# Completion semaphores for the split input-projection weight loads (w_mla and w_qk halves) in the raw-Bass hybrid GLA/MLA/MoE kernel

A Trainium2 kernel in raw Bass, reviewed for correctness before it was run.

## The reference

~~~python
import jax, jax.numpy as jnp
from jax import lax
import numpy as np
D_MODEL = 1024
BATCH = 1
SEQ = 128
DEPTH = 1
DEC_BATCH = 1
DEC_SEQ = 256
PAST_LEN = 128
GRID_W = 64
EPS = 1e-6
GLA_HEADS = 4
GLA_DK = 64
GLA_DV = 128
GLA_GATE_RANK = 16
GLA_GATE_NORM = 16.0
GLA_CHUNK = 32
GLA_KEY_W = GLA_HEADS * GLA_DK
GLA_VAL_W = GLA_HEADS * GLA_DV
MLA_HEADS = 4
Q_LORA = 256
KV_LORA = 128
NOPE_DIM = 64
ROPE_DIM = 32
V_DIM = 128
QK_DIM = NOPE_DIM + ROPE_DIM
MLA_OUT_W = MLA_HEADS * V_DIM
ROPE_THETA = 10000.0
ATTN_BLOCK = 128
MIX_W = GLA_VAL_W + MLA_OUT_W
IN_WIDTHS = (GLA_KEY_W, GLA_KEY_W, GLA_VAL_W, GLA_VAL_W, GLA_GATE_RANK, GLA_GATE_RANK, Q_LORA, KV_LORA, ROPE_DIM)
D_IN = sum(IN_WIDTHS)
N_EXPERTS = 64
TOP_K = 8
N_GROUPS = 8
TOPK_GROUPS = 4
D_EXPERT = 256
ROUTED_SCALE = 2.5
MOE_BLOCK = 128
kernel_name = 'hybrid_gla_mla_moe_diffusion_step'
def rmsnorm(x, g):
    xf = x.astype(jnp.float32)
    xf = xf * lax.rsqrt(jnp.mean(xf * xf, axis=-1, keepdims=True) + EPS)
    return xf.astype(x.dtype) * g
def to_heads(x, n_heads):
    b, l, w = x.shape
    return x.reshape(b, l, n_heads, w // n_heads).transpose(0, 2, 1, 3)
def grid_positions(length):
    rows = length // GRID_W
    r = jnp.repeat(jnp.arange(rows, dtype=jnp.float32), GRID_W)
    col = jnp.tile(jnp.arange(GRID_W, dtype=jnp.float32), rows)
    return r, col
def rope1d(x, pos):
    half = x.shape[-1] // 2
    inv_freq = ROPE_THETA ** (-jnp.arange(half, dtype=jnp.float32) / half)
    ang = (pos[:, None] * inv_freq[None, :])[:, None, :]
    cos, sin = jnp.cos(ang).astype(x.dtype), jnp.sin(ang).astype(x.dtype)
    x1, x2 = x[..., :half], x[..., half:]
    return jnp.concatenate([x1 * cos - x2 * sin, x1 * sin + x2 * cos], axis=-1)
def axial_rope(x, rows, cols):
    nope, rot = x[..., :NOPE_DIM], x[..., NOPE_DIM:]
    a = ROPE_DIM // 2
    rot = jnp.concatenate([rope1d(rot[..., :a], rows), rope1d(rot[..., a:], cols)], axis=-1)
    return jnp.concatenate([nope, rot], axis=-1)
def gla_chunked(q, k, v, logg, s0):
    b_, h_, l_, dk = q.shape
    dv = v.shape[-1]
    n = l_ // GLA_CHUNK
    qc = q.reshape(b_, h_, n, GLA_CHUNK, dk)
    kc = k.reshape(b_, h_, n, GLA_CHUNK, dk)
    vc = v.reshape(b_, h_, n, GLA_CHUNK, dv)
    cum = jnp.cumsum(logg.astype(jnp.float32).reshape(b_, h_, n, GLA_CHUNK, dk), axis=3)
    causal = jnp.tril(jnp.ones((GLA_CHUNK, GLA_CHUNK), dtype=bool))[:, :, None]
    rel = cum[:, :, :, :, None, :] - cum[:, :, :, None, :, :]
    decay = jnp.exp(jnp.where(causal, rel, -jnp.inf))
    attn = jnp.einsum('bhnijd,bhnjd->bhnij', qc[:, :, :, :, None, :] * decay, kc)
    o_intra = jnp.einsum('bhnij,bhnjv->bhniv', attn, vc)
    cum_last = cum[:, :, :, -1:, :]
    u = jnp.einsum('bhncd,bhncv->bhndv', kc * jnp.exp(cum_last - cum), vc).astype(jnp.float32)
    chunk_decay = jnp.exp(cum_last[:, :, :, 0, :])
    def step(s, inp):
        dec, upd = inp
        return dec[..., None] * s + upd, s
    s_final, s_enter = lax.scan(step, s0.astype(jnp.float32),
                                (jnp.moveaxis(chunk_decay, 2, 0), jnp.moveaxis(u, 2, 0)))
    s_enter = jnp.moveaxis(s_enter, 0, 2)
    o_inter = jnp.einsum('bhncd,bhndv->bhncv', qc * jnp.exp(cum), s_enter)
    o = (o_intra + o_inter).reshape(b_, h_, l_, dv)
    return o.astype(v.dtype), s_final.astype(v.dtype)
def mla_keys_values(ckv_n, krope, lp):
    b_, l_, _ = ckv_n.shape
    kv = (ckv_n @ lp['w_ukv']).reshape(b_, l_, MLA_HEADS, NOPE_DIM + V_DIM)
    k_rope = jnp.broadcast_to(krope[:, :, None, :], (b_, l_, MLA_HEADS, ROPE_DIM))
    k = rmsnorm(jnp.concatenate([kv[..., :NOPE_DIM], k_rope], axis=-1), lp['g_qk_k'])
    return k, kv[..., NOPE_DIM:]
def block_attention(q, k, v):
    b_, l_, h_, dk = q.shape
    nb = l_ // ATTN_BLOCK
    qb = (q * dk ** -0.5).reshape(b_, nb, ATTN_BLOCK, h_, dk).transpose(1, 0, 3, 2, 4)
    def one_block(qblk):
        s = jnp.einsum('bhqd,bkhd->bhqk', qblk, k).astype(jnp.float32)
        p = jax.nn.softmax(s, axis=-1).astype(v.dtype)
        return jnp.einsum('bhqk,bkhd->bqhd', p, v)
    o = lax.map(one_block, qb)
    return o.transpose(1, 0, 2, 3, 4).reshape(b_, l_, h_, v.shape[-1])
def token_mixers(h, lp, s0_f, s0_b, ctx_ckv, ctx_krope):
    b_, l_, _ = h.shape
    split_idx = np.cumsum(IN_WIDTHS)[:-1].tolist()
    q_g, k_g, v_g, g_g, lr_f, lr_b, cq, ckv, krope = jnp.split(h @ lp['w_in'], split_idx, axis=-1)
    q_g = to_heads(q_g, GLA_HEADS) * GLA_DK ** -0.5
    k_g = to_heads(k_g, GLA_HEADS)
    v_g = to_heads(v_g, GLA_HEADS)
    logg_f = to_heads(jax.nn.log_sigmoid((lr_f @ lp['w_gk_fwd'] + lp['b_gk_fwd']).astype(jnp.float32)) / GLA_GATE_NORM, GLA_HEADS)
    logg_b = to_heads(jax.nn.log_sigmoid((lr_b @ lp['w_gk_bwd'] + lp['b_gk_bwd']).astype(jnp.float32)) / GLA_GATE_NORM, GLA_HEADS)
    o_f, s_f = gla_chunked(q_g, k_g, v_g, logg_f, s0_f)
    flip = lambda t: jnp.flip(t, axis=2)
    o_b, s_b = gla_chunked(flip(q_g), flip(k_g), flip(v_g), flip(logg_b), s0_b)
    o_g = (o_f + flip(o_b)).transpose(0, 2, 1, 3)
    o_g = rmsnorm(o_g, lp['g_gla_out']) * jax.nn.silu(g_g.reshape(b_, l_, GLA_HEADS, GLA_DV))
    ckv_n = rmsnorm(ckv, lp['g_kv_lora'])
    q_m = (rmsnorm(cq, lp['g_q_lora']) @ lp['w_uq']).reshape(b_, l_, MLA_HEADS, QK_DIM)
    q_m = rmsnorm(q_m, lp['g_qk_q'])
    k_m, v_m = mla_keys_values(ckv_n, krope, lp)
    if ctx_ckv is not None:
        rows, cols = grid_positions(l_)
        q_m = axial_rope(q_m, rows, cols)
        k_m = axial_rope(k_m, rows, cols)
        k_c, v_c = mla_keys_values(ctx_ckv, ctx_krope, lp)
        k_m = jnp.concatenate([k_m, k_c], axis=1)
        v_m = jnp.concatenate([v_m, v_c], axis=1)
    o_m = block_attention(q_m, k_m, v_m)
    mixed = jnp.concatenate([o_g.reshape(b_, l_, GLA_VAL_W), o_m.reshape(b_, l_, MLA_OUT_W)], axis=-1)
    return mixed @ lp['w_out'], s_f, s_b, ckv_n, krope
def moe(h, lp):
    b_, l_, d = h.shape
    t = h.reshape(-1, d)
    n_tok = t.shape[0]
    scores = jax.nn.sigmoid((t @ lp['w_router']).astype(jnp.float32))
    sel = scores + lp['b_router'].astype(jnp.float32)
    grp_score = lax.top_k(sel.reshape(n_tok, N_GROUPS, N_EXPERTS // N_GROUPS), 2)[0].sum(-1)
    _, top_g = lax.top_k(grp_score, TOPK_GROUPS)
    g_mask = jax.nn.one_hot(top_g, N_GROUPS, dtype=jnp.float32).sum(-2) > 0
    e_mask = jnp.repeat(g_mask, N_EXPERTS // N_GROUPS, axis=-1)
    _, top_e = lax.top_k(jnp.where(e_mask, sel, -jnp.inf), TOP_K)
    w = jnp.take_along_axis(scores, top_e, axis=-1)
    w = w / jnp.sum(w, axis=-1, keepdims=True) * ROUTED_SCALE
    gates = jnp.sum(jax.nn.one_hot(top_e, N_EXPERTS, dtype=jnp.float32) * w[..., None], axis=-2)
    nb = n_tok // MOE_BLOCK
    def block(args):
        tb, gb = args
        a = jax.nn.silu(jnp.einsum('td,edf->tef', tb, lp['w_exp_gate'])) * jnp.einsum('td,edf->tef', tb, lp['w_exp_up'])
        a = a * gb[:, :, None].astype(a.dtype)
        return jnp.einsum('tef,efd->td', a, lp['w_exp_down'])
    routed = lax.map(block, (t.reshape(nb, MOE_BLOCK, d), gates.reshape(nb, MOE_BLOCK, N_EXPERTS))).reshape(n_tok, d)
    shared = (jax.nn.silu(t @ lp['w_sh_gate']) * (t @ lp['w_sh_up'])) @ lp['w_sh_down']
    return (routed + shared).reshape(b_, l_, d)
def adaln_layer(x, mod, lp, s0_f, s0_b, ctx_ckv, ctx_krope):
    sh1, sc1, gt1, sh2, sc2, gt2 = jnp.split(mod, 6, axis=-1)
    h = rmsnorm(x, lp['g_norm1']) * (1 + sc1) + sh1
    mix, s_f, s_b, ckv_n, krope = token_mixers(h, lp, s0_f, s0_b, ctx_ckv, ctx_krope)
    x = x + gt1 * mix
    h = rmsnorm(x, lp['g_norm2']) * (1 + sc2) + sh2
    x = x + gt2 * moe(h, lp)
    return x, s_f, s_b, ckv_n, krope
def setup_inputs(seed: int = 0) -> dict:
    key = jax.random.key(seed)
    ks = iter(jax.random.split(key, 40))
    nrm = lambda shape, scale: jax.random.normal(next(ks), shape, jnp.float32) * scale
    gain = lambda shape: 1.0 + nrm(shape, 0.02)
    D, L = D_MODEL, DEPTH
    return {
        'x_prompt': nrm((BATCH, SEQ, D), 1.0),
        'x_sample': nrm((DEC_BATCH, DEC_SEQ, D), 1.0),
        'c': nrm((DEC_BATCH, D), 1.0),
        'state_gla_fwd': nrm((DEC_BATCH, L, GLA_HEADS, GLA_DK, GLA_DV), 0.5),
        'state_gla_bwd': nrm((DEC_BATCH, L, GLA_HEADS, GLA_DK, GLA_DV), 0.5),
        'cache_mla_ckv': nrm((DEC_BATCH, L, PAST_LEN, KV_LORA), 1.0),
        'cache_mla_krope': nrm((DEC_BATCH, L, PAST_LEN, ROPE_DIM), 1.0),
        'c_ctx': nrm((D,), 1.0),
        'w_ada': nrm((L, D, 6 * D), 0.5 * D ** -0.5),
        'b_ada': nrm((L, 6 * D), 0.02),
        'g_norm1': gain((L, D)),
        'g_norm2': gain((L, D)),
        'w_in': nrm((L, D, D_IN), D ** -0.5),
        'w_gk_fwd': nrm((L, GLA_GATE_RANK, GLA_KEY_W), GLA_GATE_RANK ** -0.5),
        'b_gk_fwd': nrm((L, GLA_KEY_W), 0.1),
        'w_gk_bwd': nrm((L, GLA_GATE_RANK, GLA_KEY_W), GLA_GATE_RANK ** -0.5),
        'b_gk_bwd': nrm((L, GLA_KEY_W), 0.1),
        'g_gla_out': gain((L, GLA_DV)),
        'g_q_lora': gain((L, Q_LORA)),
        'w_uq': nrm((L, Q_LORA, MLA_HEADS * QK_DIM), Q_LORA ** -0.5),
        'g_kv_lora': gain((L, KV_LORA)),
        'w_ukv': nrm((L, KV_LORA, MLA_HEADS * (NOPE_DIM + V_DIM)), KV_LORA ** -0.5),
        'g_qk_q': gain((L, QK_DIM)),
        'g_qk_k': gain((L, QK_DIM)),
        'w_out': nrm((L, MIX_W, D), MIX_W ** -0.5),
        'w_router': nrm((L, D, N_EXPERTS), D ** -0.5),
        'b_router': nrm((L, N_EXPERTS), 0.01),
        'w_exp_gate': nrm((L, N_EXPERTS, D, D_EXPERT), D ** -0.5),
        'w_exp_up': nrm((L, N_EXPERTS, D, D_EXPERT), D ** -0.5),
        'w_exp_down': nrm((L, N_EXPERTS, D_EXPERT, D), D_EXPERT ** -0.5),
        'w_sh_gate': nrm((L, D, D_EXPERT), D ** -0.5),
        'w_sh_up': nrm((L, D, D_EXPERT), D ** -0.5),
        'w_sh_down': nrm((L, D_EXPERT, D), D_EXPERT ** -0.5),
    }
def reference(x_prompt, x_sample, c, state_gla_fwd, state_gla_bwd, cache_mla_ckv, cache_mla_krope,
              c_ctx, w_ada, b_ada, g_norm1, g_norm2, w_in, w_gk_fwd, b_gk_fwd, w_gk_bwd, b_gk_bwd,
              g_gla_out, g_q_lora, w_uq, g_kv_lora, w_ukv, g_qk_q, g_qk_k, w_out,
              w_router, b_router, w_exp_gate, w_exp_up, w_exp_down, w_sh_gate, w_sh_up, w_sh_down):
    xp, xs = x_prompt, x_sample
    new_f, new_b, new_ckv, new_kr = [], [], [], []
    for l in range(DEPTH):
        lp = {'g_norm1': g_norm1[l], 'g_norm2': g_norm2[l], 'w_in': w_in[l],
              'w_gk_fwd': w_gk_fwd[l], 'b_gk_fwd': b_gk_fwd[l], 'w_gk_bwd': w_gk_bwd[l], 'b_gk_bwd': b_gk_bwd[l],
              'g_gla_out': g_gla_out[l], 'g_q_lora': g_q_lora[l], 'w_uq': w_uq[l],
              'g_kv_lora': g_kv_lora[l], 'w_ukv': w_ukv[l], 'g_qk_q': g_qk_q[l], 'g_qk_k': g_qk_k[l],
              'w_out': w_out[l], 'w_router': w_router[l], 'b_router': b_router[l],
              'w_exp_gate': w_exp_gate[l], 'w_exp_up': w_exp_up[l], 'w_exp_down': w_exp_down[l],
              'w_sh_gate': w_sh_gate[l], 'w_sh_up': w_sh_up[l], 'w_sh_down': w_sh_down[l]}
        mod_ctx = (jax.nn.silu(c_ctx) @ w_ada[l] + b_ada[l])[None, None, :]
        mod_lat = (jax.nn.silu(c) @ w_ada[l] + b_ada[l])[:, None, :]
        zeros = jnp.zeros((xp.shape[0], GLA_HEADS, GLA_DK, GLA_DV), jnp.float32)
        xp, s_f, s_b, ckv_n, kr = adaln_layer(xp, mod_ctx, lp, zeros, zeros, None, None)
        new_f.append(s_f)
        new_b.append(s_b)
        new_ckv.append(ckv_n)
        new_kr.append(kr)
        xs, _, _, _, _ = adaln_layer(xs, mod_lat, lp, state_gla_fwd[:, l], state_gla_bwd[:, l],
                                     cache_mla_ckv[:, l], cache_mla_krope[:, l])
    return (xp, xs, jnp.stack(new_f, axis=1), jnp.stack(new_b, axis=1),
            jnp.stack(new_ckv, axis=1), jnp.stack(new_kr, axis=1))
_drawn_inputs = setup_inputs
def setup_inputs(seed=0):
    import zlib
    import numpy as np
    out = dict(_drawn_inputs(seed))
    spreads = {}
    factors = {'state_gla_fwd': 8.0,
     'state_gla_bwd': 6.768,
     'cache_mla_krope': 3.385,
     'g_gla_out': 12.898,
     'g_q_lora': 8.0,
     'g_kv_lora': 2.964,
     'g_qk_q': 8.0,
     'g_qk_k': 8.0,
     'g_norm2': 4.325}
    for name, (base, spread) in spreads.items():
        noise = np.random.default_rng([zlib.crc32(name.encode()), seed]).standard_normal(out[name].shape)
        drawn = base * np.exp(spread * noise) if base else spread * noise
        out[name] = __import__('jax').numpy.asarray(drawn.astype(out[name].dtype))
    for name, factor in factors.items():
        out[name] = (out[name] * factor).astype(out[name].dtype)
    return out
~~~

## The kernel before

This version failed with a semaphore race:

~~~text
SemaphoreRace: PE (I-565) waits for semaphore $103 w_mla_in >= 16, which can be met by SP (I-161) (incremented it to 16) and also by SP (I-179) (incremented it to 32): on hardware the wait may pass after either.
~~~

Parts that the change does not touch are left out, as marked.

~~~python
from contextlib import ExitStack
import numpy as np
import concourse.bass as bass
from concourse import mybir
F32 = mybir.dt.float32
F32R = mybir.dt.float32r
BF16 = mybir.dt.bfloat16
I32 = mybir.dt.int32
ALU = mybir.AluOpType
ACT = mybir.ActivationFunctionType
AX = mybir.AxisListType
P = 128
D = 1024
NC = D // P
NT = 3
TOK = NT * P
EPS = 1e-6
GH, GDK, GDV = 4, 64, 128
MH, NOPE, ROPE, VD = 4, 64, 32, 128
QK = NOPE + ROPE
QL, KL = 256, 128
NE, NG, TOPG, TOPK, DE = 64, 8, 4, 8, 256
SCALE_OUT = 2.5
GATE_NORM = 16.0
GRID_W = 64
THETA = 10000.0
SLOT = 64
QTR = 32
QPU = P // QTR
PAIR = 2 * P
WIDE = 14
NMAIN = NE // 2
NOVER = 56
NUNIT = NMAIN + NOVER // 2
UNITS = NUNIT + 2
NJOB = NE + NOVER
QMAIN, QOVER = NMAIN * QPU, 2 * NOVER
GCOL = 2 * QPU + 2
# ... lines 39 to 70 left out
CW = {}
# ... lines 72 to 78 left out
CONST_W = _o
KEEP = ("ident", "strict", "ones", "slot")
LATE = ("token", "mine", "number", "over", "percol", "minus", "rankof", "qoff", "step", "four")
KEEP_W, LATE_W = (sum(CW[_n][1] for _n in _k) for _k in (KEEP, LATE))
RW = {}
# ... lines 84 to 87 left out
ROW_W = _o
RT_W = 3072
KB = 1024
def rows_pc(w, n):
    return w.rearrange("(p c) n -> p c n", c=NC)
def build(nc, A, O):
    ctx = ExitStack()
    with ctx:
# ... lines 96 to 98 left out
        def sem(name):
            return ctx.enter_context(nc.semaphore(name))
# ... lines 101 to 122 left out
        cols = at("cols", 92.75, [P, 80])
        w_mla = at("w_mla", 94, [P, NC, 448])
        w_qk = at("w_qk", 108, [P, NC, 512])
        w_v = at("w_v", 124, [P, NC, 512])
        w_g = at("w_g", 140, [P, NC, 512])
# ... lines 128 to 134 left out
        state1 = at("state1", 120, [P, 4, 2, GDV])
        ada1 = at("ada1", 156, [P, NC, 2, 512])
        ada2 = [at("ada2a", 156, [P, 2 * D]), at("ada2b", 179, [P, 2 * D])]
        w_uq = at("w_uq", 164, [P, 2, MH * QK])
        w_ukv = at("w_ukv", 167, [P, MH * (NOPE + VD)])
        modrow = at("modrow", 171, [P, 2, 512])
        g2m = at("g2m", 175, [P, 512])
        v_sb = at("v_sb", 187, [P, NT, GH * GDV])
        g_sb = at("g_sb", 193, [P, NT, GH * GDV])
        qkT = at("qkT", 199, [P, 4, TOK])
        stateP = at("stateP", 199, [P, 2, 2, GH, GDV])
        mod1 = at("mod1", 34, [P, 2, 256])
        sq = at("sq", 42, [P, D])
        sq2 = at("sq2", 34, [P, 4 * MH * QK])
        osq = at("osq", 20, [P, GH * GDV])
        ident, strict, ones = (keep[:, k * P:(k + 1) * P] for k in range(3))
        slotrow = keep[:, 3 * P:3 * P + PAIR]
        TCW, o = {}, 0
        for n, (_, w) in CW.items():
            if n not in KEEP + LATE:
                TCW[n] = (o, w)
                o += w
        def tc(n):
            return tconst[:, TCW[n][0]:TCW[n][0] + TCW[n][1]]
        def row(n):
            return rows[:, RW[n][0]:RW[n][0] + RW[n][1]]
        small_used = [0]
        def sm(*shape):
            n = int(np.prod(shape))
            a = small[:, small_used[0]:small_used[0] + n]
            small_used[0] += n
            if len(shape) == 2:
                a = a.rearrange("p (a b) -> p a b", b=shape[1])
            if len(shape) == 3:
                a = a.rearrange("p (a b c) -> p a b c", b=shape[1], c=shape[2])
            return a
        ccol = cols[:, 0:16].rearrange("p (s c) -> p s c", s=2)
        g1col = cols[:, 16:24]
        bcol = cols[:, 24:40].rearrange("p (j c) -> p j c", j=2)
        gkcol = cols[:, 40:44]
        silu_c = sm(NC, 2)
        cexp = sm(2, NC)
        ss1 = sm(NT)
        v1 = sm(NT)
        r1 = sm(NT)
        t1 = sm(NT)
        modc = sm(2 * NC, 2)
        scale1 = sm(NC, 2)
        wgk = at("wgk", 5.5, [32, 2, 2, P])
        lrT = at("lrT", 7.5, [32, TOK])
        lrM = at("lrM", 4.875, [P, NT, 32])
        ss2, v2, r2, t2 = sm(2, NT), sm(2, NT), sm(2, NT), sm(2, NT)
        ssk, vk, rk, tk = sm(4, MH), sm(4, MH), sm(4, MH), sm(4, MH)
        ssq, vq, rq, tq = sm(NT, MH), sm(NT, MH), sm(NT, MH), sm(NT, MH)
        sso, vo, ro, to = sm(NT, MH), sm(NT, MH), sm(NT, MH), sm(NT, MH)
        nmax, psum_p, rden = sm(NT, MH), sm(NT, MH), sm(NT, MH)
        gsm = sm(3, 12)
        gex = sm(3, 12)
        gtot = sm(2, NT)
        gqs = at("gqs", 9.0, [P, QK])
        ps = ctx.enter_context(nc.psum_tensor("ps", [P, 8, 512], F32))
        names = ("consts_in x_in cols_in w_mla_in w_qk_in w_v_in w_g_in w_u_in cache_in state_in brow_in bank0_zero modrow_zero "
                 "w_out_in silu_ready mod1_sb modT_done xn_ready h_ready xT_done xT_sb proj_done proj_sb "
                 "ada1_used misc_done misc_sb rn_in rn_ln rn_out cqn_ready ckv_ready gate_e gate_l gate_d "
                 "decay_ready qe_ready kend_ready smp_ready krope_ready key_ready qry_ready max_ready prob_ready "
                 "silu_g mix_ready ada2_done ada2_sb dve_chain act_chain pool_chain out_done zero_ready mod_cols mod_out gt1_in nm_in x10_in wo_done wo_sb hr_done hr_sb "
                 "mix_done lr_sb").split()
        S = {n: sem(n) for n in names}
        ada1_in = [sem(f"ada1_in{k}") for k in range(NC)]
        ada2_in = [sem(f"ada2_in{k}") for k in range(2)]
        gt1 = at("gt1", 164, [P, 2, D])
        add2 = at("add2", 172, [P, 2, D])
        mul2 = [at("mul2p", 16, [P, D]), at("mul2s", 180, [P, D])]
        xtmp = at("xtmp", 118, [P, D])
        w_router = at("w_router", 122, [P, NC, NE])
        x1 = at("x1", 46, [P, NT, D])
        sq3 = at("sq3", 186, [P, D])
        h2 = at("h2", 34, [P, NT, D])
        h2T = at("h2T", 62, [P, NC, TOK])
        h2h = at("h2h", 10, [P, NT, NC, P], F32R)
        h2l = at("h2l", 22, [P, NT, NC, P], F32R)
        w_shgu = at("w_shgu", 94, [P, 2, NC, DE])
        w_shd = at("w_shd", 174, [P, 2, D])
        sh_sil = at("sh_sil", 61, [P, DE])
        sh_a = [at(f"sh_a{t}", 58 + t, [P, DE]) for t in range(NT)]
        sh_aT = at("sh_aT", 74, [P, 2, P])
        acc = at("acc", 34, [P, NT, D])
        rt = at("rt", 190, [P, RT_W])
        rtb = at("rtb", 202, [P, 3 * NE + 2 * P + NE + 2], BF16)
        posq = at("posq", 5.5, [P, NT, UNITS * QPU])
        jobs = at("jobs", 9.5, [1, NJOB + 1], I32)
        gmov = at("gmov", 182, [P, NT, UNITS, GCOL], F32R)
        late = at("late", 203.25, [P, LATE_W])
        raw_gu = [[at(f"raw_gu{k}{j}", 78 + 32 * k + 16 * j, [P, 2, NC, DE]) for j in range(2)] for k in range(2)]
        raw_dn = [[at(f"raw_dn{k}{j}", 142 + 16 * k + 8 * j, [P, 2, D]) for j in range(2)] for k in range(2)]
        xs = at("xs", 46, [P, NC, PAIR])
        ys = at("ys", 54, [P, 2, D], F32R)
        pick = at("pick", 190, [P, NT, PAIR], F32R)
        place = at("place", 193, [P, 2, TOK], F32R)
        act_a = at("act_a", 196, [P, DE])
        ast = at("ast", 197, [P, 2, P])
        sil = at("sil", 198, [P, DE])
        LCW, o = {}, 0
        for n in LATE:
            LCW[n] = (o, CW[n][1])
            o += CW[n][1]
        def lc(n):
            return late[:, LCW[n][0]:LCW[n][0] + LCW[n][1]]
        token, mine, number = lc("token"), lc("mine"), lc("number")
        x1b = at("x1b", 10, [P, NT, D])
        gt2 = at("gt2", 22, [P, 2, D])
        x1_dram = nc.dram_tensor("x1_spill", [P, NT, D], F32, kind="Internal").ap()
        mod_dram = nc.dram_tensor("mod_spill", [4, 2, D], F32, kind="Internal").ap()
        rt_used = [0]
        def rtile(*shape):
            n = int(np.prod(shape))
            a = rt[:, rt_used[0]:rt_used[0] + n]
            rt_used[0] += n
            assert rt_used[0] <= RT_W
            if len(shape) == 2:
                a = a.rearrange("p (a b) -> p a b", b=shape[1])
            if len(shape) == 3:
                a = a.rearrange("p (a b c) -> p a b c", b=shape[1], c=shape[2])
            return a
        score, select, weight, picked = (rtile(NT, NE) for _ in range(4))
        top2 = rtile(NT * NG, 8)
        gscore, grank, gmask = rtile(NT, NG), rtile(NT, NG), rtile(NT, NG)
        gcmp, gcmp2 = rtile(NT, NG, NG), rtile(NT, NG, NG)
        top8 = rtile(NT, 8)
        wsum = rtile(NT)
        posp = rtile(NT, NE)
# ... lines 266 to 268 left out
        cmpc = rtile(TOK // SLOT)
        owner, owner2, offs = rtile(NOVER), rtile(NOVER), rtile(NOVER)
        poT, gaT = rtile(NT, P), rtile(NT, P)
        pcmp = rtile(NOVER // 4)
        gslot, gtok, gtmp = sm(2), sm(2), sm(2, 2 * QPU)
        maskb = rtb[:, 0:3 * NE].rearrange("p (t e) -> p t e", e=NE)
        strictb, onesb = rtb[:, 3 * NE:3 * NE + P], rtb[:, 3 * NE + P:3 * NE + 2 * P]
        slotsb, countb = rtb[:, 3 * NE + 2 * P:4 * NE + 2 * P], rtb[:, 4 * NE + 2 * P:]
        ss3, v3, r3, t3 = sm(NT), sm(NT), sm(NT), sm(NT)
        names2 = ("x1_in w_router_in shgu_in shd_in late_in x1_out x1_ready sq_done h2_ready "
                 "score_ready mask_ready cnt_sb ownm_ready owner_ready jobs_ready tables_ready sh_sil_ready sh_a_ready "
                 "h2h_ready h2l_ready shared_done zeroed tail_in y_ready y_out "
                 "pick_ready gtmp_ready gather_done xs_act xs_dve gates_done slots_done place_ready up_done silu_done gated "
                 "turned ast_ready y_done yh_done yl_done scat_done acc_done").split()
        S.update({n: sem(n) for n in names2})
        gu_in = [sem(f"gu_in{k}") for k in range(2)]
        dn_in = [sem(f"dn_in{k}") for k in range(2)]
        block = ctx.enter_context(nc.Block())
        lat = [(0, 0), (1, 1), (1, 2)]
        misc = (["lrT"] + [f"z{k}" for k in range(4)] + ["ckvT", "cqT0", "cqT1"]
                + [f"kv{t}{n}" for t in range(4) for n in range(2)] + [f"qm{t}" for t in range(NT)]
                + [f"keyT{h}" for h in range(MH)] + [f"qryT{h}" for h in range(MH)]
                + ["A00", "A01", "kendT0", "kendT1", "U0", "U1", "p0T", "o0"] + [f"p1T{h}" for h in range(MH)]
                + ["A10", "A11", "pv0", "pv1", "o1", "mT00", "mT01"] + [f"p2T{h}" for h in range(MH)]
                + ["A20", "A21", "pv2", "mT10", "mT11", "o2", "mT20", "mT21"]
                + ["sg0", "sg1", "pos", "key", "tabP", "tabG", "tabR", "sg2", "tabJ", "tabK", "start", "sa0", "sd00", "sd01",
                   "overR", "overJ", "overK", "sa1", "sd10", "sd11", "sa2", "sd20", "sd21"])
        misc_no = {n: k for k, n in enumerate(misc)}
        proj = ([f"mla{t}" for t in range(NT)] + [f"qk{k}" for k in range(4)] + [f"v{t}" for t in range(NT)]
                + [f"g{t}" for t in range(NT)] + ["s0"] + [f"s{t}{h}" for t in (1, 2) for h in range(MH)])
        proj_no = {n: k for k, n in enumerate(proj)}
        wo = [f"wo{t}{n}" for t in range(NT) for n in range(2)]
        wo_no = {n: k for k, n in enumerate(wo)}
        hr = [f"{n}{t}{x}" for t in range(NT) for n, x in (("h", 0), ("h", 1), ("r", ""))]
        hr_no = {n: k for k, n in enumerate(hr)}
        NADA = 16
        def mbank(n, w=512):
            return ps[:, 5 + misc_no[n] % 3, 0:w]
        def pbank(n, w=512):
            return ps[:, proj_no[n] % 4, 0:w]
        def wbank(n):
            return ps[:, (4, 2, 3)[wo_no[n] % 3], :]
        def hbank(n, w=512):
            return ps[:, hr_no[n] % 2, 0:w]
        combos = [(0, 0), (1, 0), (0, 1), (1, 2)]
        @block.sync
        def _(sp):
            def load(dst, src, s, n=16):
                sp.dma_start(dst, src).then_inc(S[s], n)
            load(keep[:], A["c_keep"], "consts_in")
            load(x_sb[:, 0, :], A["x_prompt"][0], "x_in")
            load(x_sb[:, 1:3, :], A["x_sample"][0].rearrange("(t p) d -> p t d", p=P), "x_in")
            load(cols[:, 0:44], A["c_cols"], "cols_in")
            w_ada = rows_pc(A["w_ada"][0], 6 * D)
            w_in = A["w_in"][0].rearrange("(c p) n -> p c n", p=P)
            low, high = slice(0, NC // 2), slice(NC // 2, NC)
            for h in range(2):
                for c in range(NC):
                    if h:
                        sp.wait_ge(S["ada1_used"], c + 1)
                    cols_ = w_ada[:, c, 0:2 * D].rearrange("p (j n) -> p j n", j=2)[:, :, h * 512:(h + 1) * 512]
                    sp.dma_start(ada1[:, c], cols_).then_inc(ada1_in[c], 16)
                if not h:
                    load(w_mla[:, low], w_in[:, low, 1536:1984], "w_mla_in")
            load(w_qk[:, low], w_in[:, low, 0:512], "w_qk_in")
            load(w_mla[:, high], w_in[:, high, 1536:1984], "w_mla_in")
            load(w_qk[:, high], w_in[:, high, 0:512], "w_qk_in")
            load(tconst[:], A["c_trunk"], "consts_in")
            load(rows[:], A["c_rows"].partition_broadcast(P), "consts_in")
            load(wgk[:], A["c_wgk"], "consts_in")
            load(krope[:, 3, :], A["cache_mla_krope"][0, 0], "cache_in")
            load(ckvn[:, 3, :], A["cache_mla_ckv"][0, 0], "cache_in")
            load(w_v[:], w_in[:, :, 512:1024], "w_v_in")
            load(w_g[:], w_in[:, :, 1024:1536], "w_g_in")
            sp.wait_ge(S["ada1_used"], 2 * NC)
            load(w_uq[:], A["w_uq"][0].rearrange("(p c) n -> p c n", c=2), "w_u_in")
            load(w_ukv[:], A["w_ukv"][0], "w_u_in")
            bias = A["b_ada"][0:1, 2 * D:].rearrange("a (j n m) -> a j n m", n=4, m=512)
            sp.wait_ge(S["modrow_zero"], 1)
            for n in range(4):
                load(modrow[32 * n:32 * n + 2], bias[:, :, n].partition_broadcast(2), "brow_in")
            for n in range(2):
                load(g2m[32 * n:32 * n + 2], A["g_norm2"][0:1, n * 512:(n + 1) * 512].partition_broadcast(2), "brow_in")
            for k in range(NADA):
                j, c = k // NC, k % NC
                if k > 1:
                    sp.wait_ge(S["ada2_done"], k - 1)
                sp.dma_start(ada2[k % 2][:], w_ada[:, c, (2 + 2 * j) * D:(4 + 2 * j) * D]).then_inc(ada2_in[k % 2], 16)
                if k == 7:
                    sp.wait_ge(S["proj_done"], proj_no["qk3"] + 1)
                    load(state0[:, 0], A["state_gla_fwd"][0, 0].rearrange("(b h) k v -> (h k) b v", h=2), "state_in")
                    load(state0[:, 1], A["state_gla_bwd"][0, 0].rearrange("(b h) k v -> (h k) b v", h=2), "state_in")
                    sp.wait_ge(S["ckv_ready"], 1)
                    sp.dma_start(O["new_ckv"][0, 0], ckvn[:, 0, :]).then_inc(S["out_done"], 16)
                    sp.dma_start(O["new_krope"][0, 0], mla[:, 0, QL + KL:]).then_inc(S["out_done"], 16)
            sp.wait_ge(S["proj_done"], proj_no["g2"] + 1)
            load(w_out[:], rows_pc(A["w_out"][0], D), "w_out_in")
            sp.wait_ge(S["ada2_sb"], 2)
            for j in range(2):
                for n in range(4):
                    sp.dma_start(mod_dram[2 * j + n // 2, :, n % 2 * 512:(n % 2 + 1) * 512], modrow[32 * n:32 * n + 2, j])\
                        .then_inc(S["mod_out"], 16)
            sp.wait_ge(S["out_done"], 32)
            load(x1[:, 0, :], A["x_prompt"][0], "x10_in")
            sp.wait_ge(S["mod_out"], 16 * 8)
            for s in range(2):
                load(gt1[:, s], mod_dram[0, s:s + 1].partition_broadcast(P), "gt1_in")
            for s in range(2):
                load(add2[:, s], mod_dram[1, s:s + 1].partition_broadcast(P), "nm_in")
                load(mul2[s][:], mod_dram[2, s:s + 1].partition_broadcast(P), "nm_in")
            sp.wait_ge(S["misc_sb"], misc_no["U1"] + 1)
            for d, name in ((0, "new_fwd"), (1, "new_bwd")):
                sp.dma_start(O[name][0, 0].rearrange("(b h) k v -> (h k) b v", h=2), state1[:, d]).then_inc(S["out_done"], 16)
            sp.wait_ge(S["misc_done"], misc_no["pv2"] + 1)
            sp.dma_start(x1[:, 1:3, :], A["x_sample"][0].rearrange("(t p) d -> p t d", p=P)).then_inc(S["x1_in"], 16)
            sp.wait_ge(S["misc_done"], misc_no["o2"] + 1)
            sp.wait_ge(S["out_done"], 64)
            sp.dma_start(w_router[:], rows_pc(A["w_router"][0], NE)).then_inc(S["w_router_in"], 16)
            def load_gu(half, experts, js=(0, 1)):
                for j in js:
                    e = experts[j]
                    sp.dma_start(raw_gu[half][j][:, 0], gate_of(e)).then_inc(gu_in[half], 16)
                    sp.dma_start(raw_gu[half][j][:, 1], up_of(e)).then_inc(gu_in[half], 16)
            def load_dn(half, experts):
                for j, e in enumerate(experts):
                    sp.dma_start(raw_dn[half][j][:], down_of(e)).then_inc(dn_in[half], 16)
            def gate_of(e):
                return A["w_exp_gate"][0, e].rearrange("(p c) n -> p c n", c=NC)
            def up_of(e):
                return A["w_exp_up"][0, e].rearrange("(p c) n -> p c n", c=NC)
            def down_of(e):
                return A["w_exp_down"][0, e].rearrange("(p c) n -> p c n", c=2)
# ... lines 401 to 439 left out
            sp.wait_ge(S["y_out"], 16 * NT)
            sp.wait_ge(S["out_done"], 64)
        @block.tensor
        def _(pe):
# ... lines 444 to 456 left out
            def ada(n=1):
                for _ in range(n):
# ... lines 459 to 463 left out
                    if j and c == 0:
                        pe.wait_ge(S["ada2_sb"], j)
                    for n in range(4):
                        last = mm(ps[32 * n:32 * n + 2, 4, :], silu_c[:, c, :], ada2[k % 2][:, n * 512:(n + 1) * 512], c == 0, c == NC - 1)
                    last.then_inc(S["ada2_done"], 1)
                    ada_next[0] += 1
            pe.wait_ge(S["silu_ready"], 1)
            pe.wait_ge(S["bank0_zero"], 1)
            def ada1_piece(h, c):
                pe.wait_ge(ada1_in[c], 16 * (h + 1))
                for j in range(2):
                    for q in range(2):
                        r = 32 * (2 * j + q)
                        last = mm(ps[r:r + 2, 4 * h, 0:256], silu_c[:, c, :], ada1[:, c, j, q * 256:(q + 1) * 256], c == 0, c == NC - 1)
                last.then_inc(S["ada1_used"], 1)
            def mod_t(h):
                pe.wait_ge(S["mod1_sb"], h + 1)
                if h:
                    pe.wait_ge(S["xT_sb"], NC)
                for k in range(4):
                    rows_ = ident[0:98, 32 * (k // 2):32 * (k // 2) + 66].rearrange("p (j s) -> p j s", s=2)[:, 0::32, :]
                    last = mm(ps[:, 5, 16 * h + 4 * k:16 * h + 4 * k + 4], mod1[0:98, h, k % 2 * P:(k % 2 + 1) * P], rows_, True, True)
                last.then_inc(S["modT_done"], 1)
            def token_rows(n, t, w, cs=range(NC)):
                o = (open_proj(n) if cs[0] == 0 else pbank(n))[:, 0:w.shape[2]]
                for c in cs:
                    if n == "mla0":
                        pe.wait_ge(S["h_ready"], c + 1)
                    last = mm(o, hT[:, c, t * P:(t + 1) * P], w[:, c, :], c == 0, c == NC - 1)
                if cs[-1] == NC - 1:
                    last.then_inc(S["proj_done"], 1)
            def qk_rows(k, cs=range(NC)):
                if cs[0] == 0 and k:
                    pe.wait_ge(S["lr_sb"], NT)
                o = (open_proj(f"qk{k}") if cs[0] == 0 else pbank(f"qk{k}"))[:, 0:TOK]
                for c in cs:
                    last = mm(o, w_qk[:, c, k * P:(k + 1) * P], hT[:, c, :], c == 0, c == NC - 1)
                if cs[-1] == NC - 1:
                    last.then_inc(S["proj_done"], 1)
            for c in range(NC):
                ada1_piece(0, c)
            pe.wait_ge(S["consts_in"], 16)
            mod_t(0)
            pe.wait_ge(S["xn_ready"], 1)
            for k in range(NC):
                if k == 1:
                    pe.wait_ge(S["mod_cols"], 1)
                if k >= 4:
                    pe.wait_ge(S["xT_sb"], k - 3)
                for t in range(NT):
                    last = nc.tensor.transpose(ps[:, 4 + k % 4, t * P:(t + 1) * P], x_sb[:, t, k * P:(k + 1) * P], ident)
                last.then_inc(S["xT_done"], 1)
            pe.wait_ge(S["w_mla_in"], 16)
            first, second = range(NC // 2), range(NC // 2, NC)
            pe.wait_ge(S["mod1_sb"], 1)
            token_rows("mla0", 0, w_mla, first)
            pe.wait_ge(S["xT_sb"], 5)
            for c in range(3):
                ada1_piece(1, c)
            token_rows("mla1", 1, w_mla, first)
            for c in range(3, 6):
                ada1_piece(1, c)
            token_rows("mla2", 2, w_mla, first)
            for c in range(6, NC):
                ada1_piece(1, c)
            mod_t(1)
            pe.wait_ge(S["w_qk_in"], 16)
            qk_rows(0, first)
            pe.wait_ge(S["w_mla_in"], 32)
            for t in range(NT):
                token_rows(f"mla{t}", t, w_mla, second)
            pe.wait_ge(S["w_qk_in"], 32)
            for k in range(4):
                qk_rows(k, second if k == 0 else range(NC))
                if k == 0:
                    pe.wait_ge(S["lr_sb"], NT)
                    o = open_misc("lrT")
                    for t in range(NT):
                        last = nc.tensor.transpose(o[0:32, t * P:(t + 1) * P], lrM[:, t, :], ident)
                    last.then_inc(S["misc_done"], 1)
                ada()
                if k == 1:
                    pe.wait_ge(S["misc_sb"], misc_no["lrT"] + 1)
                    pe.wait_ge(S["consts_in"], 64)
                    for g in range(4):
                        o = open_misc(f"z{g}")
                        mm(o[:, 0:TOK], wgk[:, g // 2, g % 2, :], lrT[:], True, True).then_inc(S["misc_done"], 1)
                    pe.wait_ge(S["ckv_ready"], 1)
                    pe.wait_ge(S["cache_in"], 32)
                    o = open_misc("ckvT")
                    for t in range(4):
                        last = nc.tensor.transpose(o[:, t * P:(t + 1) * P], ckvn[:, t, :], ident)
                    last.then_inc(S["misc_done"], 1)
                    pe.wait_ge(S["cqn_ready"], 1)
                    for c in range(2):
                        o = open_misc(f"cqT{c}")
                        for t in range(NT):
                            last = nc.tensor.transpose(o[:, t * P:(t + 1) * P], mla[:, t, c:QL:2], ident)
                        last.then_inc(S["misc_done"], 1)
                    ada()
            pe.wait_ge(S["w_v_in"], 16)
            token_rows("v0", 0, w_v)
            ada(2)
            pe.wait_ge(S["w_u_in"], 32)
            pe.wait_ge(S["misc_sb"], misc_no["ckvT"] + 1)
            for t in range(4):
                for n in range(2):
                    o = open_misc(f"kv{t}{n}")
                    mm(o[:, 0:384], ckvnT[:, t * P:(t + 1) * P], w_ukv[:, n * 384:(n + 1) * 384], True, True)\
                        .then_inc(S["misc_done"], 1)
            pe.wait_ge(S["misc_sb"], misc_no["cqT1"] + 1)
            for t in range(NT):
                o = open_misc(f"qm{t}")
                for c in range(2):
                    last = mm(o[:, 0:MH * QK], cqT[:, c, t * P:(t + 1) * P], w_uq[:, c, :], c == 0, c == 1)
                last.then_inc(S["misc_done"], 1)
            ada()
            for t in (1, 2):
                token_rows(f"v{t}", t, w_v)
                ada()
            pe.wait_ge(S["w_g_in"], 16)
            for t in range(2):
                token_rows(f"g{t}", t, w_g)
                ada(2)
            pe.wait_ge(S["key_ready"], 1)
            for h in range(MH):
                o = open_misc(f"keyT{h}")
                for t in range(4):
                    last = nc.tensor.transpose(o[0:QK, t * P:(t + 1) * P], key[:, t, h, :], ident)
                last.then_inc(S["misc_done"], 1)
            pe.wait_ge(S["qry_ready"], 1)
            for h in range(MH):
                o = open_misc(f"qryT{h}")
                for t in range(NT):
                    last = nc.tensor.transpose(o[0:QK, t * P:(t + 1) * P], qry[:, t, h, :], ident)
                last.then_inc(S["misc_done"], 1)
            ada()
# ... lines 601 to 690 left out
            def out_half(t, n, cs=range(NC)):
                k = wo_no[f"wo{t}{n}"]
                if cs[0] == 0:
                    pe.wait_ge(S["misc_sb"], misc_no[f"mT{t}1"] + 1)
                    if k == 0:
                        pe.wait_ge(S["ada2_sb"], 2)
                    elif k < 3:
                        pe.wait_ge(S["proj_sb"], proj_no["s21"] + 1)
                    else:
                        pe.wait_ge(S["wo_sb"], k - 2)
                o = wbank(f"wo{t}{n}")
                for c in cs:
                    last = mm(o, mixedT[:, c, t % 2 * P:(t % 2 + 1) * P], w_out[:, c, n * 512:(n + 1) * 512], c == 0, c == NC - 1)
                if cs[-1] == NC - 1:
                    last.then_inc(S["wo_done"], 1)
            def open_hr(n):
                k = hr_no[n]
                if k < 2:
                    pe.wait_ge(S["proj_sb"], len(proj))
                else:
                    pe.wait_ge(S["hr_sb"], k - 1)
                return hbank(n)
            def h2_t(t):
                pe.wait_ge(S["h2_ready"], t + 1)
                for n in range(2):
                    o = open_hr(f"h{t}{n}")
                    for c in range(4):
                        last = nc.tensor.transpose(o[:, c * P:(c + 1) * P], h2[:, t, 4 * n + c::NC], ident)
                    last.then_inc(S["hr_done"], 1)
            def router(t):
                pe.wait_ge(S["w_router_in"], 16)
                pe.wait_ge(S["hr_sb"], hr_no[f"h{t}1"] + 1)
                o = open_hr(f"r{t}")[:, 0:NE]
                for c in range(NC):
                    last = mm(o, h2T[:, c, t * P:(t + 1) * P], w_router[:, c, :], c == 0, c == NC - 1)
                last.then_inc(S["hr_done"], 1)
            def shared_up(t):
                pe.wait_ge(S["shgu_in"], 32)
# ... lines 729 to 882 left out
            pe.wait_ge(S["tables_ready"], 1)
            pe.wait_ge(S["hr_sb"], len(hr))
            pe.wait_ge(S["wo_sb"], len(wo))
            pe.wait_ge(S["h2l_ready"], NT)
            pe.wait_ge(S["misc_sb"], len(misc))
# ... lines 888 to 918 left out
        def _(act):
            chain = [0]
            def own(i):
                chain[0] += 1
                i.then_inc(S["act_chain"], 1)
                act.wait_ge(S["act_chain"], chain[0])
            roots = [0]
            def root(v, t, r):
# ... lines 927 to 938 left out
            act.wait_ge(S["cols_in"], 16)
            nc.scalar.activation(cexp, ccol, ACT.Exp, scale=-1.0).then_inc(S["silu_g"], 1)
            act.wait_ge(S["x_in"], 32)
            for t in range(NT):
# ... lines 943 to 1005 left out
            def h2_take(t):
                for n in range(2):
                    act.wait_ge(S["hr_done"], hr_no[f"h{t}{n}"] + 1)
                    nc.scalar.copy(h2T[:, 4 * n:4 * n + 4, t * P:(t + 1) * P],
                                   hbank(f"h{t}{n}").rearrange("p (c j) -> p c j", c=4)).then_inc(S["hr_sb"], 1)
            def scores_take(t):
                act.wait_ge(S["hr_done"], hr_no[f"r{t}"] + 1)
                nc.scalar.activation(score[:, t, :], hbank(f"r{t}", NE), ACT.Exp, scale=-1.0).then_inc(S["score_ready"], 1)
                act.wait_ge(S["score_ready"], t + 1)
                act.sem_inc(S["hr_sb"], 1)
            def high_x(t):
                nc.scalar.copy(h2h[:, t], h2[:, t].rearrange("p (j c) -> p c j", c=NC)).then_inc(S["h2h_ready"], 1)
# ... lines 1018 to 1074 left out
        def _(dve):
            V = nc.vector
            chain = [0]
            def own(i):
                chain[0] += 1
                i.then_inc(S["dve_chain"], 1)
                dve.wait_ge(S["dve_chain"], chain[0])
            roots = [0]
            def root(v, t, r, last=None):
# ... lines 1084 to 1094 left out
            def mod_rows(j):
                dve.wait_ge(S["ada2_done"], NC * (j + 1))
                dve.wait_ge(S["brow_in"], 16 * 6)
                m = modrow[0:98, j]
                last = V.tensor_tensor(m, m, ps[0:98, 4, :], ALU.add)
                if j:
                    own(last)
                    for n in range(2):
                        m = modrow[32 * n:32 * n + 2, 1]
                        last = V.scalar_tensor_tensor(m, m, 1.0, g2m[32 * n:32 * n + 2], ALU.add, ALU.mult)
                        own(last) if not n else None
                last.then_inc(S["ada2_sb"], 1)
            V.memset(ps[:, 0, :], 0.0).then_inc(S["bank0_zero"], 1)
            dve.wait_ge(S["silu_g"], 1)
            own(V.tensor_scalar(cexp, cexp, 1.0, None, ALU.add))
            own(V.reciprocal(cexp, cexp))
# ... lines 1111 to 1117 left out
            for h in range(2):
# ... lines 1119 to 1127 left out
                own(V.scalar_tensor_tensor(scale1[:, a:b], modc[:, NC + a:NC + b, :], 1.0, g1col[:, a:b].unsqueeze(2).to_broadcast([P, 4, 2]),
                                           ALU.add, ALU.mult))
                dve.sem_inc(S["mod_cols"], 1)
                for c in range(a, b):
                    dve.wait_ge(S["xT_sb"], c + 1)
# ... lines 1133 to 1274 left out
            def mix_b(t):
                root(vo[:, t], to[:, t], ro[:, t])
                dve.wait_ge(S["mix_ready"], t + 1)
                dve.wait_ge(S["misc_sb"], misc_no[f"pv{t}"] + 1)
                og = mixed[:, t, 0:512].rearrange("p (h w) -> p h w", h=GH)
# ... lines 1280 to 1299 left out
            dve.wait_ge(S["misc_sb"], misc_no["U1"] + 1)
            dve.wait_ge(S["zero_ready"], 1)
            def g(kind, d, b, t):
                k = d * 6 + b * 3 + t
# ... lines 1304 to 1329 left out
            def residual(t, ns=range(2)):
                s = min(t, 1)
                for n in ns:
                    h = slice(n * 512, (n + 1) * 512)
                    dve.wait_ge(S["wo_done"], wo_no[f"wo{t}{n}"] + 1)
                    V.tensor_tensor(xtmp[:, h], wbank(f"wo{t}{n}"), gt1[:, s, h], ALU.mult).then_inc(S["wo_sb"], 1)
                    dve.wait_ge(S["wo_sb"], wo_no[f"wo{t}{n}"] + 1)
                    last = V.tensor_tensor(x1[:, t, h], x1[:, t, h], xtmp[:, h], ALU.add)
                    if n:
                        last.then_inc(S["x1_ready"], 1)
            def norm2(t):
# ... lines 1341 to 1346 left out
                V.tensor_tensor(h2[:, t], h2[:, t], add2[:, s], ALU.add).then_inc(S["h2_ready"], 1)
            dve.wait_ge(S["x10_in"], 16)
            dve.wait_ge(S["gt1_in"], 32)
            dve.wait_ge(S["out_done"], 64)
            residual(0)
            mix_b(2)
            dve.wait_ge(S["nm_in"], 64)
            norm2(0)
            mixed_take(2)
# ... lines 1356 to 1569 left out
        def _(pool):
            G = nc.gpsimd
# ... lines 1572 to 1575 left out
            for t in range(NT):
                i = G.tensor_copy(krope[:, t, :], mla[:, t, QL + KL:])
                i.then_inc(S["pool_chain"], 1)
            pool.wait_ge(S["pool_chain"], NT)
            for t in range(4):
                i = G.tensor_copy(key[:, t, :, NOPE:], krope[:, t, :].unsqueeze(1).to_broadcast([P, MH, ROPE]))
                i.then_inc(S["pool_chain"], 1)
            pool.wait_ge(S["pool_chain"], NT + 4)
            pool.sem_inc(S["krope_ready"], 1)
            pool.wait_ge(S["qe_ready"], 1)
            G.memset(stateP[:], 0.0).then_inc(S["zero_ready"], 1)
            for t in range(NT):
                pool.wait_ge(S["proj_sb"], proj_no[f"g{t}"] + 1)
                gw = g_sb[:, t, :].rearrange("p (h w) -> p h w", h=GH)
                G.tensor_tensor(gw, gw, row("g_gla_out").unsqueeze(1).to_broadcast([P, GH, GDV]), ALU.mult)\
                    .then_inc(S["mix_ready"], 1)
_OUTS = [("y_prompt", (1, P, D)), ("y_sample", (1, 2 * P, D)), ("new_fwd", (1, 1, GH, GDK, GDV)),
         ("new_bwd", (1, 1, GH, GDK, GDV)), ("new_ckv", (1, 1, P, KL)), ("new_krope", (1, 1, P, ROPE))]
_WHOLE = ("x_prompt", "x_sample", "state_gla_fwd", "state_gla_bwd", "cache_mla_ckv", "cache_mla_krope", "w_ada", "b_ada",
          "g_norm2", "w_in", "w_uq", "w_ukv", "w_out", "w_router", "w_exp_gate", "w_exp_up", "w_exp_down", "w_sh_gate",
          "w_sh_up", "w_sh_down")
def kernel(**inputs):
# ... lines 1598 to 1620 left out
    A = {n: nc.dram_tensor(f"in_{n}", v.shape, _mybir.dt.from_np(v.dtype), kind="ExternalInput").ap()
         for n, v in arrays.items()}
    O = {n: nc.dram_tensor(f"out_{n}", s, _mybir.dt.float32, kind="ExternalOutput").ap() for n, s in _OUTS}
# ... lines 1624 to 1627 left out
~~~

## The change

The w_mla and w_qk weights arrive in two halves along the contraction, so the tensor engine can start projections on the first four row chunks while the rest is still loading. The change gives each second half its own semaphore, `w_mla2_in` and `w_qk2_in`. Each of the four loads then has one producer and one threshold of 16, and a wait for a first half can no longer be met by the completion of a second half.

~~~diff
--- before.py
+++ after.py
@@ -196,9 +196,9 @@
         names = ("consts_in x_in cols_in w_mla_in w_qk_in w_v_in w_g_in w_u_in cache_in state_in brow_in bank0_zero modrow_zero "
                  "w_out_in silu_ready mod1_sb modT_done xn_ready h_ready xT_done xT_sb proj_done proj_sb "
                  "ada1_used misc_done misc_sb rn_in rn_ln rn_out cqn_ready ckv_ready gate_e gate_l gate_d "
                  "decay_ready qe_ready kend_ready smp_ready krope_ready key_ready qry_ready max_ready prob_ready "
-                 "silu_g mix_ready ada2_done ada2_sb dve_chain act_chain pool_chain out_done zero_ready mod_cols mod_out gt1_in nm_in x10_in wo_done wo_sb hr_done hr_sb "
+                 "silu_g mix_ready ada2_done ada2_sb dve_chain act_chain pool_chain out_done zero_ready w_mla2_in w_qk2_in mod_cols mod_out gt1_in nm_in x10_in wo_done wo_sb hr_done hr_sb "
                  "mix_done lr_sb").split()
         S = {n: sem(n) for n in names}
         ada1_in = [sem(f"ada1_in{k}") for k in range(NC)]
         ada2_in = [sem(f"ada2_in{k}") for k in range(2)]
@@ -330,10 +330,10 @@
                     sp.dma_start(ada1[:, c], cols_).then_inc(ada1_in[c], 16)
                 if not h:
                     load(w_mla[:, low], w_in[:, low, 1536:1984], "w_mla_in")
             load(w_qk[:, low], w_in[:, low, 0:512], "w_qk_in")
-            load(w_mla[:, high], w_in[:, high, 1536:1984], "w_mla_in")
-            load(w_qk[:, high], w_in[:, high, 0:512], "w_qk_in")
+            load(w_mla[:, high], w_in[:, high, 1536:1984], "w_mla2_in")
+            load(w_qk[:, high], w_in[:, high, 0:512], "w_qk2_in")
             load(tconst[:], A["c_trunk"], "consts_in")
             load(rows[:], A["c_rows"].partition_broadcast(P), "consts_in")
             load(wgk[:], A["c_wgk"], "consts_in")
             load(krope[:, 3, :], A["cache_mla_krope"][0, 0], "cache_in")
@@ -528,12 +528,12 @@
                 ada1_piece(1, c)
             mod_t(1)
             pe.wait_ge(S["w_qk_in"], 16)
             qk_rows(0, first)
-            pe.wait_ge(S["w_mla_in"], 32)
+            pe.wait_ge(S["w_mla2_in"], 16)
             for t in range(NT):
                 token_rows(f"mla{t}", t, w_mla, second)
-            pe.wait_ge(S["w_qk_in"], 32)
+            pe.wait_ge(S["w_qk2_in"], 16)
             for k in range(4):
                 qk_rows(k, second if k == 0 else range(NC))
                 if k == 0:
                     pe.wait_ge(S["lr_sb"], NT)
~~~

## The check

The check is the build for the chip, then a run in the instruction-level simulator with its race detector on. The run must end, and the outputs must be finite and agree with the reference within bounds. The ways it can end:

A. it passes
B. a data race: two accesses to the same memory (SBUF, PSUM or DRAM) that nothing orders, a PSUM bank conflict among them
C. a semaphore race: a wait that different increments can meet, or an increment or clear that is not ordered with a wait and can change what the wait sees
D. deadlock or hang: instructions wait on each other for ever, whether the build finds the cycle, the simulator stops, or the run times out
E. NaN or inf turns up in an output or on the way
F. wrong values: finite, but they differ from the reference by more than the check allows
G. a read of memory that was never written or still holds another tile's data, or an access out of bounds
H. the build refuses the kernel: no space, an operand or instruction that the hardware rules do not allow, or a check of the builder such as low-precision accumulation
I. the chip stops the program with an error

## The review, before the run

**Changed semaphores.** `w_mla_in`, `w_mla2_in`, `w_qk_in` and `w_qk2_in` now each receive exactly one `load` of 16.
- PE waits `w_mla_in >= 16` before the `first` chunks and `w_mla2_in >= 16` before `token_rows(..., second)`.
- PE waits `w_qk_in >= 16` before `qk_rows(0, first)` and `w_qk2_in >= 16` before the `k` loop.
- No visible wait for 32 is left on the old names, so none can hang. The reported race is closed, and so is its twin on w_qk.
- Both new names are in `names`. The lists total roughly 120 semaphores, and `w_mla_in` was $103, so the count stays under the 256 on the core, of which some are reserved.

**Other DMA semaphores with several loads.**
- `x_in`: two loads, ACT waits 32. Safe.
- `ada1_in[c]`: the second load is issued after `sp.wait_ge(S["ada1_used"], c + 1)`, which PE raises after its wait for 16. Ordered.
- `ada2_in`: reloads follow `ada2_done >= k - 1`. Ordered.
- `cache_in` 32, `w_u_in` 32, `brow_in` 96, `mod_out` 128, `gt1_in` 32, `nm_in` 64: full totals. Safe.
- `out_done`: SP itself waits 32 before issuing the state stores. Ordered.
- `consts_in`: four loads (`keep`, `tconst`, `rows`, `wgk`), total 64. PE waits for **16** before `mod_t(0)` and for 64 before the `z` matmuls. The first is a partial wait.

**Working `consts_in` out.** `keep` is SP's first load. `tconst` is issued after the `h = 1` loop, whose last wait is `ada1_used >= 8`. PE raises that eighth count at the end of `ada1_piece(0, 7)`. Only then does PE run `pe.wait_ge(S["consts_in"], 16)`.

SP can therefore pass its wait, issue ada1 piece 7, `w_qk` low, `w_mla` high, `w_qk` high and `tconst`, with nothing ordering PE's wait before the `tconst` increment. The later `ada1_used >= 2 * NC` would give that order, but it stands after the constant loads.

No shown line makes SP wait for `consts_in` either. `silu_ready` descends from `cols_in`, and `ada1_used` from `ada1_in`.

This resembles the relation that failed before: a wait for 16, and a second SP load on the same semaphore issued after the same loop. The Trainium skill's DMA page says two DMAs in flight on one semaphore can fill a count with each other's engine completions, so with two in flight 16 need not mean that the first has landed. The data at stake is `ident`, used by `mod_t` and every transpose.

The earlier report need not have exposed this. `w_mla` high precedes `tconst` in SP's stream, so a detector that fires when the second increment arrives would have stopped at w_mla first. The counter-argument is timing. PE normally reaches this wait long before `tconst` lands, so a detector that looks only at increments already made would stay silent.

**PSUM.**
- `mla0..2` and `qk0` hold banks 0 to 3 as open groups.
- `ada1_piece(1, c)` uses bank 4 after `xT_sb >= 5`, when the transpose for k=4 has left it.
- `ada1_piece(0, c)` uses bank 0, drained by `mod1_sb >= 1` before `mla0` opens.
- `mod_t(1)` on bank 5 waits for `xT_sb >= NC`.
- No group's start clears another open group in its bank.

**SBUF reuse.** `w_uq` and `w_ukv` overlay `ada1` but wait for `ada1_used >= 16`. The high halves write chunks 4 to 7, disjoint from those PE reads first.

**Deadlock.** SP has no new wait, and the new PE waits depend only on loads already issued. Safe.

**Numerics.** Splitting the contraction keeps the chunk order and the `c == 0` / `c == NC - 1` flags. Unchanged.

**Least trusted place:** `pe.wait_ge(S["consts_in"], 16)` against `load(tconst[:], A["c_trunk"], "consts_in")`.

Chances: A 0.37, B 0.05, C 0.47, D 0.03, E 0.01, F 0.03, G 0.02, H 0.01, I 0.01.

Forecast: C

## The result

The version read memory that it had not written, or went out of bounds.

~~~text
RuntimeError: Attempt to read data for psum tensor ps (id: 1) accessed memory that's partially uninitialized
~~~

## The repair

A later version passed the same check. Against the failing version:

~~~diff
--- before.py
+++ after.py
@@ -1098,18 +1098,19 @@
                 m = modrow[0:98, j]
                 last = V.tensor_tensor(m, m, ps[0:98, 4, :], ALU.add)
                 if j:
                     own(last)
                     for n in range(2):
                         m = modrow[32 * n:32 * n + 2, 1]
                         last = V.scalar_tensor_tensor(m, m, 1.0, g2m[32 * n:32 * n + 2], ALU.add, ALU.mult)
                         own(last) if not n else None
                 last.then_inc(S["ada2_sb"], 1)
+            V.memset(ps[:, 4, TOK:], 0.0)
             V.memset(ps[:, 0, :], 0.0).then_inc(S["bank0_zero"], 1)
             dve.wait_ge(S["silu_g"], 1)
             own(V.tensor_scalar(cexp, cexp, 1.0, None, ALU.add))
             own(V.reciprocal(cexp, cexp))
             V.tensor_tensor(silu_c.rearrange("p c s -> p s c"), cexp, ccol, ALU.mult).then_inc(S["silu_ready"], 1)
             dve.wait_ge(S["rn_ln"], 1)
             V.tensor_scalar(v1, ss1, 1.0 / D, EPS, ALU.mult, ALU.add).then_inc(S["rn_in"], 1)
             root(v1, t1, r1)
             for t in range(NT):
~~~

## Why

**The fault.** The change to the semaphores does not cause it. It lies in a DVE read that the change leaves alone:

`last = V.tensor_tensor(m, m, ps[0:98, 4, :], ALU.add)`

In `mod_rows(j)` this reads 98 partitions by 512 columns of PSUM bank 4. The matmuls that feed it write far less. `ada` writes `ps[32 * n:32 * n + 2, 4, :]` for n = 0 to 3, which is rows 0, 1, 32, 33, 64, 65, 96 and 97. The other 90 of the 98 rows are gaps, read only because one instruction spans all four row pairs.

**What the gap rows hold.** The x transposes write `ps[:, 4 + k % 4, t * P:(t + 1) * P]`. With k = 0 and k = 4 they land in bank 4 on all 128 partitions, but t runs over `NT` = 3 only, so they cover columns 0 to 383 (`TOK` = 384). `ada1_piece(1, c)` adds two-row writes in columns 0 to 255. `misc` uses banks 5 to 7 and `proj` banks 0 to 3. `wbank` uses bank 4 only after `ada2_sb` reaches 2, which is after both calls of `mod_rows`.

No printed line therefore writes columns 384 to 511 of the gap rows before the first `mod_rows` read. That leaves 90 × 128 = 11,520 fp32 elements unwritten. The eight live rows and the first 384 columns are written, which fits "partially uninitialized" and the tensor name `ps`.

**Why it appeared now.** `mod_rows(0)` waits for `ada2_done` to reach 8. Every `ada()` call stands behind PE's `w_mla_in` wait in code order, the wait at which the earlier version was reported. With that race gone, the run went far enough to meet the read.

**The repair.** It has one line, `V.memset(ps[:, 4, TOK:], 0.0)`. It fills exactly the columns that the transposes leave out, on all partitions. It stands on DVE before the memset that raises `bank0_zero`, and PE waits for `bank0_zero` before its first printed matmul. With it every element of `ps[0:98, 4, :]` has been written.

The gap rows are not results. The visible consumers of `modrow` are the stores of `modrow[32 * n:32 * n + 2, j]` and the `g2m` step on the same two-row slices. The memset thus makes a discarded read defined and changes no value that is used. Four adds over two-row slices would remove the read itself (not run).

**What stays open.** The message names neither bank nor instruction. Some lines that touch bank 4 are left out, so the reader is identified from the repair's extent and the visible code. The `consts_in` wait is unchanged in the version that passed, so this check does not object to it. Whether that order is guaranteed on hardware is not settled.

## On a chip

Probably only the checker objects. The Trainium skill's PSUM page says PSUM keeps what the previous kernel left, so the gap rows would add stale data, and the visible code uses only rows 32n and 32n+1 of `modrow`. VectorE lanes are independent per partition by the VectorE page, so junk there cannot reach the live rows; no chip run is shown.

## The review in hindsight

The forecast of C was wrong, and G was given 0.02. The PSUM section stopped at who holds a bank: "`ada1_piece(1, c)` uses bank 4 after `xT_sb >= 5`, when the transpose for k=4 has left it." That statement about ownership was not at fault, but the section never compared the extent of the later bank-4 read in `mod_rows` with the extents written.

The printed code had all of it: `ps[0:98, 4, :]` in `mod_rows`, the two-row outputs in `ada`, and transposes that stop at column 384. `V.memset(ps[:, 0, :], 0.0)` was a pointer, since bank 0 takes the same two-row layout and is zeroed, while no visible line does so for bank 4.

The place named as least trusted, `pe.wait_ge(S["consts_in"], 16)`, stands unchanged in the version that passed. The review's view that the w_mla and w_qk races were closed held.

## What to carry to other kernels

When one instruction reads a span of partitions to collect scattered matmul rows, list the rows and columns written and subtract them from those read; the gap rows count as read even if their results are dropped. Earlier occupants of a PSUM bank may cover part of a gap by chance, so check their column extents too. When a repair removes an early failure, review the unchanged code that the run could not reach before, not only the lines in the diff.
